# A change to a kernel

A Trainium2 kernel in Tile for eight cores. Each change is traced through the code before it is run; then its result is given, and at the end why.

## The inputs

From the reference program:

~~~python
D_MODEL = 1024
BATCH = 1
SEQ = 256
DEPTH = 1
D_MIX = D_MODEL
N_MIXERS = 4
GROUP_W = D_MIX // N_MIXERS
CONF_KERNEL = 31
CONF_GROUPS = 4
GN_EPS = 1e-5
SCONV_KERNEL = 3
ATT_HEADS = 4
HEAD_DIM = GROUP_W // ATT_HEADS
MOBA_BLOCK = 256
MOBA_TOP_K = 3
Q_BLOCK = 128
LRU_BLOCKS = 4
LRU_BLOCK_W = GROUP_W // LRU_BLOCKS
LRU_CONV = 4
LRU_C = 8.0
D_FF = 4 * D_MODEL
RMS_EPS = 1e-6
CONF_COLS = 2 * GROUP_W
SC_COLS = 3 * GROUP_W
ATT_COLS = 3 * GROUP_W
LRU_COLS = 2 * GROUP_W
IN_COLS = CONF_COLS + SC_COLS + ATT_COLS + LRU_COLS
kernel_name = "hybrid_parallel_groups_moba_rglru_conv"
_drawn_inputs = setup_float32
def setup_float32(seed: int = 0) -> dict:
    key = jax.random.key(0)
    ks = jax.random.split(key, 24)
    f32 = jnp.float32
    def nrm(k, shape, scale):
        return jax.random.normal(k, shape, f32) * scale
    def gain(k, shape):
        return 1.0 + 0.05 * jax.random.normal(k, shape, f32)
    u = jax.random.uniform(ks[20], (DEPTH, GROUP_W), f32, 0.9, 0.999)
    base = u ** (1.0 / LRU_C)
    lru_lam = jnp.log(base) - jnp.log1p(-base)
    return {
        "x": jax.random.normal(ks[0], (BATCH, SEQ, D_MODEL), f32),
        "pre_mix_g": gain(ks[1], (DEPTH, D_MODEL)),
        "w_in": nrm(ks[2], (DEPTH, D_MODEL, IN_COLS), D_MODEL ** -0.5),
        "conf_dw_w": nrm(ks[3], (DEPTH, CONF_KERNEL, GROUP_W), CONF_KERNEL ** -0.5),
        "conf_dw_b": nrm(ks[4], (DEPTH, GROUP_W), 0.02),
        "conf_gn_g": gain(ks[5], (DEPTH, GROUP_W)),
        "conf_gn_b": nrm(ks[6], (DEPTH, GROUP_W), 0.02),
        "sconv_w": nrm(ks[7], (DEPTH, SCONV_KERNEL, GROUP_W), SCONV_KERNEL ** -0.5),
        "lru_conv_w": nrm(ks[8], (DEPTH, LRU_CONV, GROUP_W), LRU_CONV ** -0.5),
        "lru_conv_b": nrm(ks[9], (DEPTH, GROUP_W), 0.02),
        "lru_wa": nrm(ks[10], (DEPTH, LRU_BLOCKS, LRU_BLOCK_W, LRU_BLOCK_W), LRU_BLOCK_W ** -0.5),
        "lru_ba": nrm(ks[11], (DEPTH, GROUP_W), 0.02),
        "lru_wx": nrm(ks[12], (DEPTH, LRU_BLOCKS, LRU_BLOCK_W, LRU_BLOCK_W), LRU_BLOCK_W ** -0.5),
        "lru_bx": nrm(ks[13], (DEPTH, GROUP_W), 0.02),
        "lru_lam": lru_lam,
        "w_out": nrm(ks[14], (DEPTH, D_MIX, D_MODEL), D_MIX ** -0.5),
        "post_mix_g": gain(ks[15], (DEPTH, D_MODEL)),
        "pre_mlp_g": gain(ks[16], (DEPTH, D_MODEL)),
        "mlp_w1": nrm(ks[17], (DEPTH, D_MODEL, D_FF), D_MODEL ** -0.5),
        "mlp_w2": nrm(ks[18], (DEPTH, D_FF, D_MODEL), D_FF ** -0.5),
        "post_mlp_g": gain(ks[19], (DEPTH, D_MODEL)),
    }
def setup_float32(seed=0):
    import zlib
    import numpy as np
    out = dict(_drawn_inputs(seed))
    spreads = {}
    factors = {'conf_dw_b': 3.614, 'conf_gn_b': 7.267, 'lru_ba': 59.076, 'lru_bx': 35.296}
    for name, (base, spread) in spreads.items():
        noise = np.random.default_rng([zlib.crc32(name.encode()), seed]).standard_normal(out[name].shape)
        drawn = base * np.exp(spread * noise) if base else spread * noise
        out[name] = __import__('jax').numpy.asarray(drawn.astype(out[name].dtype))
    for name, factor in factors.items():
        out[name] = (out[name] * factor).astype(out[name].dtype)
    return out
def setup_inputs():
    return {k: jnp.asarray(v).astype(jnp.bfloat16) for k, v in setup_float32(0).items()}
~~~

## The kernel

This version passes the check below. Parts that the changes do not touch are left out, as marked.

~~~python
import concourse.bass as bass
from concourse import mybir
from concourse.libnrt import ArmIdentity, PhysicalAddress
from concourse.replica_groups import get_dma_mask_from_physical, logical_to_physical_core_id
E = mybir.EngineType
AF = mybir.ActivationFunctionType
OP = mybir.AluOpType
AX = mybir.AxisListType
BF = mybir.dt.bfloat16
F32 = mybir.dt.float32
GROUPS = [list(range(8))]
_RANK = [ArmIdentity(k, n=128).logical % 8 for k in range(128)]
ALIKE = [x for x in range(1, 128) if all(_RANK[k] == _RANK[k ^ x] for k in range(128))]
ARM_ENGINES = [E.PE, E.DVE, E.Activation, E.Pool, E.SP]
NEG = -1.0e30
LN1P = [.9999964239, -.4998741238, .3317990258, -.2407338084, .1676540711, -.0953293897, .0360884937, -.0064535442]
def input_shard_spec():
    a8 = ("core_a", "core_b", "hbm")
    g4 = ("core_a", "core_b")
    vec = (None, g4)
    return {
        "conf_dw_w": (None, None, g4), "conf_dw_b": vec, "conf_gn_g": vec, "conf_gn_b": vec,
        "sconv_w": (None, None, g4), "lru_conv_w": (None, None, g4), "lru_conv_b": vec,
        "lru_wa": (None, g4, None, None), "lru_ba": vec, "lru_wx": (None, g4, None, None),
        "lru_bx": vec, "lru_lam": vec,
        "mlp_w1": (None, None, a8), "mlp_w2": (None, a8, None),
    }
def kernel(tc, ins, outs):
    nc = tc.nc
    V, S, P, T, SY = nc.vector, nc.scalar, nc.gpsimd, nc.tensor, nc.sync
    x = ins["x"][0]
    w_in = ins["w_in"][0]
    with tc.sbuf_pool(name="sb", bufs=1) as sb, tc.psum_pool(name="ps", bufs=1) as pp:
        def st(name, shape, dt=BF):
            return sb.tile(shape, dt, name=name)
        bank = [pp.tile([128, 512], F32, name=f"bank{i}") for i in range(8)]
        def pbf(i):
            return bank[i][:].bitcast(BF)
        xt = st("xt", [128, 2, 1024])
        wt = st("wt", [128, 8, 320])
# ... lines 41 to 43 left out
        hT = st("hT", [128, 8, 256])
        sqj = st("sqj", [128, 1024])
        sqk = st("sqk", [128, 1024])
        ident = st("ident", [128, 128])
        ones = st("ones", [128, 256])
        tri = st("tri", [128, 128])
        rows = st("rows", [8, 128])
        gcol = st("gcol", [128, 8], F32)
        ss = st("ss", [128, 2], F32)
        mhalf = st("mhalf", [128, 2], F32)
        ss2 = st("ss2", [128, 2], F32)
        rst = st("rst", [128, 2], F32)
        diag = st("diag", [128, 2, 128])
        rbc = st("rbc", [128, 256], F32)
# ... lines 58 to 65 left out
        gall = st("gall", [4, 3, 256])
# ... lines 67 to 70 left out
        epsn = st("epsn", [128, 1], F32)
        crow = st("crow", [64, 64])
        crov = st("crov", [8, 64])
        crol = st("crol", [8, 64])
        vcol = st("vcol", [128, 16], F32)
        brow = st("brow", [64, 128])
        zf = st("zf", [128, 128], F32)
        cp = st("cp", [128, 128], F32)
        lamc = st("lamc", [64, 1])
        ln_ = st("ln_", [64, 8], F32)
        ccol = st("ccol", [128, 64], F32)
        ctap = st("ctap", [128, 32])
        cmat = st("cmat", [128, 64])
        hsel = st("hsel", [128, 2])
        lconv = st("lconv", [128, 16, 64])
        sdiag = st("sdiag", [128, 3, 64])
        ua = st("ua", [128, 256])
        ub = st("ub", [128, 256])
        uc = st("uc", [128, 256])
        zb = st("zb", [128, 288])
        th = st("th", [128, 256])
        sq = st("sq", [128, 128])
        bc = st("bc", [128, 4], F32)
        gv = st("gv", [128, 2], F32)
        gr = st("gr", [128, 2], F32)
# ... lines 96 to 106 left out
        gs = st("gs", [128, 128])
        g1 = st("g1", [128, 128])
        g2 = st("g2", [128, 128])
        g3 = st("g3", [128, 128])
        gg = st("gg", [128, 128])
        wld = st("wld", [64, 2, 64])
        wab = st("wab", [128, 2, 128])
        qa = st("qa", [128, 256])
        ka = st("ka", [128, 256])
        pe_ = st("pexp", [128, 384])
        pt = st("ptT", [128, 384])
        vv = st("vv", [128, 2, 64])
        nm = st("nm", [128, 2], F32)
        sm = st("sm", [128, 2], F32)
        rsm = st("rsm", [128, 2], F32)
        sp = st("sp", [128, 4], F32)
        rsl = st("rsl", [128, 2, 32])
        gate = st("gate", [128, 16])
        dmy = st("dmy", [128, 2], F32)
        def warm(n, w=256):
            for _ in range(n):
                T.matmul(bank[7][:, 0:w], lhsT=ones[:, 0:128], rhs=ones[:, 0:w], start=True, stop=True)
        with tc.manual_schedule(engines={E.PE, E.DVE, E.Activation, E.Pool, E.SP}):
            V.memset(ones[:], 1.0)
            V.memset(crow[:], 0.0)
            V.memset(crov[:], 0.0)
            V.memset(crol[:], 0.0)
            V.memset(dmy[:], 1.0)
            V.memset(epsn[:], 1e-6)
            V.memset(mhalf[:], -0.5)
            V.memset(zb[:], 0.0)
            SY.dma_start(out=xt[:, 0, :], in_=x[0:128, :])
            S.dma_start(out=xt[:, 1, :], in_=x[128:256, :])
            P.dma_start(out=rows[:], in_=ins["pre_mix_g"][0].rearrange("(k p) -> k p", p=128))
            S.dma_start(out=crow[0:31, :], in_=ins["conf_dw_w"][0])
            S.activation(dmy[:, 0:1], dmy[:, 0:1], AF.Exp)
            pid = SY.partition_id()
            wk = w_in.rearrange("(k p) f -> p k f", p=128)
            wtv = wt[:].rearrange("p k (i f) -> p k i f", i=5)
            base = (pid // 2) * 64
            kd = pid % 2
            first = base + kd * 2048
            second = base + 768 + (1 - kd) * 512
            third = base + 512 + (1 - kd) * 1280
            for i, off in enumerate((first, first + 256, second, second + 256, third)):
                SY.dma_start(out=wtv[:, :, i], in_=wk[:, :, bass.ds(off, 64)])
            P.affine_select(out=ident[:], in_=ones[:, 0:128], pattern=[[-1, 128]], compare_op=OP.is_equal,
                            fill=0.0, base=0, channel_multiplier=1)
            P.dma_start(out=lamc[:], in_=ins["lru_lam"][0].unsqueeze(1))
            P.dma_start(out=crow[32:36, :], in_=ins["lru_conv_w"][0])
            for i, nme in enumerate(["lru_conv_b", "lru_ba", "lru_bx"]):
                P.dma_start(out=crol[i:i + 1, :], in_=ins[nme][:, :])
            SY.dma_start(out=wld[:, 0, :], in_=ins["lru_wa"][0, 0])
            SY.dma_start(out=wld[:, 1, :], in_=ins["lru_wx"][0, 0])
            for i, nme in enumerate(["conf_dw_b", "conf_gn_g", "conf_gn_b"]):
                SY.dma_start(out=crov[i:i + 1, :], in_=ins[nme][:, :])
            SY.dma_start(out=crol[4:7, :], in_=ins["sconv_w"][0])
            wov = ins["w_out"][0].rearrange("(i g c) d -> i c g d", i=4, g=4)
            wod = wo[:].rearrange("p (g s) d -> p s g d", s=2)
            for g_ in range(0, 4, 2):
                for s_, m_, i_ in ((0, 0, 0), (0, 1, 2), (1, 0, 3), (1, 1, 1)):
                    SY.dma_start(out=wod[64 * m_:64 * m_ + 64, s_, g_:g_ + 2], in_=wov[i_, :, g_:g_ + 2])
            w1v = ins["mlp_w1"][0].rearrange("(k p) f -> p k f", p=128)
            w2v = ins["mlp_w2"][0].rearrange("(k p) f -> p k f", p=128)
            for i, nme in enumerate(["post_mix_g", "pre_mlp_g", "post_mlp_g"]):
                SY.dma_start(out=gall[:, i, :], in_=ins[nme][0].rearrange("(j f) -> j f", j=4))
            SY.dma_start(out=gate[:, 0:8], in_=wo[:, 7, 0:8])
            for k in (0, 2, 4, 6, 1, 3, 5, 7):
                SY.dma_start(out=w1[:, k, :], in_=w1v[:, k, :])
            for j in range(4):
                V.tensor_copy(gsel[:, 32 * j:32 * j + 32], ident[0:4, j:j + 1].to_broadcast([4, 32]))
            warm(12)
            for aid in tc.SwitchCoreId([E.PE, E.DVE, E.Activation, E.Pool], n=128, alike=ALIKE):
                r = aid.logical % 8
                g, kind = r // 2, r % 2
                def vcols(src):
                    for hh in range(2):
                        T.transpose(pbf(6)[hh * 64:hh * 64 + 64, 512:520], src[:], ident[0:8, 0:8])
                def vcopy():
                    V.tensor_copy(vcol[:, 0:8], pbf(6)[:, 512:520])
                V.memset(rsl[:], 0.0)
                for t in range(2):
                    V.tensor_copy(rsl[:, t, 16 * t:16 * t + 16], ident[:, 16 * r:16 * r + 16])
                if kind == 0:
                    V.memset(cmat[:], -1.0 / 64)
# ... lines 192 to 194 left out
                    V.memset(hsel[64:128, 1:2], 1.0 / 64)
                    V.tensor_tensor(cmat[0:64, :], cmat[0:64, :], ident[0:64, 0:64], op=OP.add)
                    V.tensor_tensor(cmat[64:128, :], cmat[64:128, :], ident[64:128, 64:128], op=OP.add)
                else:
                    V.memset(wab[:], 0.0)
                    V.memset(zf[:], 0.0)
                for t in range(2):
                    V.scalar_tensor_tensor(sqk[:, 0:512], xt[:, t, 0:512], 1.0, xt[:, t, 0:512], op0=OP.mult, op1=OP.mult,
                                           accum_out=ss[:, t:t + 1])
                    S.activation(sqj[:, 0:512], xt[:, t, 512:1024], AF.Square, accum_out=ss2[:, t:t + 1])
                for t in range(2):
                    if t == 1:
                        T.transpose(pbf(5)[:, 0:8], rows[:], ident[0:8, 0:8])
                    for k in (0, 4, 1, 5, 2, 6, 3, 7):
                        b, o = k // 4, (k % 4) * 256
                        T.transpose(pbf(b)[:, o + t * 128:o + t * 128 + 128], xt[:, t, k * 128:(k + 1) * 128], ident[:])
                V.tensor_tensor(ss[:], ss[:], ss2[:], op=OP.add)
                V.tensor_copy(gcol[:], pbf(5)[:, 0:8])
                V.tensor_scalar(rst[:], ss[:], 1.0 / 1024, 1e-6, op0=OP.mult, op1=OP.add)
                P.tensor_tensor(rst[:], rst[:], mhalf[:], op=OP.pow)
                if kind == 0:
                    P.memset(tri[:], 0.0)
                    P.affine_select(out=tri[:], in_=tri[:], pattern=[[-1, 128]], compare_op=OP.is_ge,
                                    fill=NEG, base=0, channel_multiplier=1)
                    P.memset(qa[64:65, :], 2.0 ** (-2.0 * (g + 1)))
                    P.iota(ka[64:65, :], pattern=[[1, 256]], base=0, channel_multiplier=0,
                           allow_small_or_imprecise_dtypes=True)
                else:
                    S.activation(ln_[:, 0:1], lamc[:], AF.Abs)
                    S.activation(ln_[:, 1:2], ln_[:, 0:1], AF.Exp, scale=-1.0)
                    P.tensor_scalar(ln_[:, 3:4], lamc[:], -4.0, 0.0, op0=OP.mult, op1=OP.max)
                    P.tensor_scalar(ln_[:, 2:3], ln_[:, 1:2], 4.0 * LN1P[7], 4.0 * LN1P[6], op0=OP.mult, op1=OP.add)
                    for a_ in LN1P[5::-1]:
                        P.tensor_scalar(ln_[:, 2:3], ln_[:, 2:3], ln_[:, 1:2], 4.0 * a_, op0=OP.mult, op1=OP.add)
                    for hh in range(2):
                        P.tensor_scalar(sp[hh * 64:hh * 64 + 64, 0:1], ln_[:, 2:3], ln_[:, 1:2], ln_[:, 3:4],
                                        op0=OP.mult, op1=OP.add)
                for k in range(4):
                    V.tensor_scalar(hT[:, k, :], pbf(0)[:, k * 256:k * 256 + 256], gcol[:, k:k + 1], None, op0=OP.mult)
                    S.activation(hT[:, 4 + k, :], pbf(1)[:, k * 256:k * 256 + 256], AF.Copy, scale=gcol[:, 4 + k:5 + k])
                for hh in range(2):
                    T.transpose(pbf(6)[hh * 64:hh * 64 + 64, 0:64], crow[:], ident[0:64, 0:64])
                for j in range(4):
                    for t in range(2):
                        T.matmul(bank[7][32 * j:32 * j + 32, 256:512], lhsT=rsl[:, t, :],
                                 rhs=xt[:, t, 256 * j:256 * j + 256], start=t == 0, stop=t == 1,
                                 tile_position=(0, 32 * j))
                psA, psB = bank[2][:, 0:256], bank[3][:, 0:256]
                for t in range(2):
                    V.tensor_scalar(diag[:, t, :], ident[:], rst[:, t:t + 1], None, op0=OP.mult)
                V.tensor_copy(ccol[:], pbf(6)[:, 0:64])
                for i, k in enumerate((0, 4, 1, 5, 2, 6, 3, 7)):
                    T.matmul(psA, lhsT=wt[:, k, 0:128], rhs=hT[:, k, :], start=i == 0, stop=i == 7)
                    if i == 5:
                        for t in range(2):
                            T.matmul(bank[5][:, t * 128:t * 128 + 128], lhsT=ones[:, 0:128], rhs=diag[:, t, :],
                                     start=True, stop=True)
                S.copy(rbc[:], bank[5][:, 0:256])
                if kind == 0:
                    V.tensor_scalar(ctap[0:64, 0:31], ccol[0:64, 0:31], 0.5, None, op0=OP.mult)
                    V.tensor_scalar(ctap[64:128, 0:30], ccol[64:128, 1:31], 0.5, None, op0=OP.mult)
                    tapv = ctap[:].rearrange("p (i two) -> p i two", two=2)
                    for hf in range(2):
                        P.tensor_tensor(lconv[:, 8 * hf:8 * hf + 8, :], cmat[:].unsqueeze(1).to_broadcast([128, 8, 64]),
                                        tapv[:, 8 * hf:8 * hf + 8, 0:1].to_broadcast([128, 8, 64]), op=OP.mult)
                    V.tensor_tensor(ua[:], psA, rbc[:], op=OP.mult)
                    S.activation(th[0:64, :], ua[64:128, :], AF.Tanh, scale=0.5)
                    for k in range(8):
                        T.matmul(psB, lhsT=wt[:, k, 128:256], rhs=hT[:, k, :], start=k == 0, stop=k == 7)
                    V.scalar_tensor_tensor(qa[0:64, :], psB[0:64, :], 0.125, rbc[0:64, :], op0=OP.mult, op1=OP.mult)
                    V.scalar_tensor_tensor(zb[0:64, 30:286], th[0:64, :], 1.0, ua[0:64, :], op0=OP.add, op1=OP.mult)
                    V.tensor_copy(zb[64:128, 29:285], zb[0:64, 30:286])
                    vcols(crov)
                    for t in range(2):
                        for k in range(8):
                            T.matmul(bank[4][:, t * 64:t * 64 + 64], lhsT=hT[:, k, t * 128:t * 128 + 128],
                                     rhs=wt[:, k, 256:320], start=k == 0, stop=k == 7)
                    V.tensor_tensor(ka[0:64, :], psB[64:128, :], rbc[64:128, :], op=OP.mult)
                    vcopy()
                    V.tensor_copy(brow[:], vcol[0:64, 0:1].to_broadcast([64, 128]))
                    V.tensor_scalar(bc[:, 1:3], vcol[:, 1:3], 0.5, None, op0=OP.mult)
                    psc = bank[0][:, 0:128]
                    for i in range(16):
                        for hh in range(2):
                            T.matmul(bank[0][hh * 64:hh * 64 + 64, 0:128], lhsT=lconv[:, i, :],
                                     rhs=zb[:, 2 * i + 128 * hh:2 * i + 128 * hh + 128], start=i == 0, stop=False)
                    for hh in range(2):
                        T.matmul(bank[0][hh * 64:hh * 64 + 64, 0:128], lhsT=cmat[0:64, :], rhs=brow[:],
                                 start=False, stop=True)
                    s0, s1 = bank[1][:, 0:128], bank[2][:, 0:256]
                    T.matmul(s0, lhsT=qa[0:65, 0:128], rhs=ka[0:65, 0:128], start=True, stop=False)
                    T.matmul(s0, lhsT=ident[:], rhs=tri[:], start=False, stop=True)
                    T.matmul(s1, lhsT=qa[0:65, 128:256], rhs=ka[0:65, :], start=True, stop=False)
                    T.matmul(bank[2][:, 128:256], lhsT=ident[:], rhs=tri[:], start=False, stop=True)
                    S.activation(sq[:], psc, AF.Square)
                    V.tensor_reduce(nm[:, 0:1], s0, axis=AX.X, op=OP.max, negate=True)
                    T.matmul(bank[5][:, 300:302], lhsT=sq[:], rhs=hsel[:], start=True, stop=True)
                    V.tensor_scalar(gv[:], bank[5][:, 300:302], 1e-5, None, op0=OP.add)
                    P.tensor_tensor(gr[:], gv[:], mhalf[:], op=OP.pow)
                    V.tensor_reduce(nm[:, 1:2], s1, axis=AX.X, op=OP.max, negate=True)
                    S.activation(pe_[:, 0:128], s0, AF.Exp, bias=nm[:, 0:1], accum_out=sm[:, 0:1])
                    S.copy(f1[:], psc)
                    S.activation(pe_[:, 128:384], s1, AF.Exp, bias=nm[:, 1:2], accum_out=sm[:, 1:2])
                    for t in range(2):
                        V.tensor_scalar(vv[:, t, :], bank[4][:, t * 64:t * 64 + 64], rst[:, t:t + 1], None, op0=OP.mult)
                    warm(8)
                    for hh in range(2):
                        V.tensor_scalar(diag[:, hh, :], ident[:], gr[:, hh:hh + 1], None, op0=OP.mult)
                    for hh in range(2):
                        T.matmul(bank[5][hh * 64:hh * 64 + 64, 0:128], lhsT=ones[:, 0:64], rhs=diag[:, hh, :],
                                 start=True, stop=True)
                    V.reciprocal(rsm[:], sm[:])
                    V.tensor_scalar(pe_[:, 0:128], pe_[:, 0:128], rsm[:, 0:1], None, op0=OP.mult)
                    V.tensor_scalar(pe_[:, 128:384], pe_[:, 128:384], rsm[:, 1:2], None, op0=OP.mult)
                    for t in range(3):
                        T.transpose(pbf(2)[:, t * 128:t * 128 + 128], pe_[:, t * 128:t * 128 + 128], ident[:])
                    V.tensor_tensor(f2[:], f1[:], bank[5][:, 0:128], op=OP.mult)
                    S.activation(f3[:], f2[:], AF.Tanh, scale=bc[:, 1:2], bias=bc[:, 2:3])
                    V.tensor_copy(pt[:], pbf(2)[:, 0:384])
                    pso = bank[3][64:128, 0:256]
                    warm(2)
                    T.matmul(pso, lhsT=vv[:, 0, :], rhs=pt[:, 0:256], start=True, stop=False)
                    T.matmul(bank[3][64:128, 128:256], lhsT=vv[:, 1, :], rhs=pt[:, 256:384], start=False, stop=True)
                    V.tensor_scalar(f4[:], f2[:], bc[:, 1:2], bc[:, 2:3], op0=OP.mult, op1=OP.add)
                    S.copy(y[64:128, :], pso)
                    for hh in range(2):
                        q = slice(hh * 64, hh * 64 + 64)
                        V.scalar_tensor_tensor(y[0:64, hh * 128:hh * 128 + 128], f3[q, :], 1.0, f4[q, :],
                                               op0=OP.add, op1=OP.mult)
                    S.activation(dmy[:, 1:2], dmy[:, 1:2], AF.Sqrt)
                else:
                    for i in range(2):
                        V.tensor_scalar(lconv[0:64, i, :], ident[0:64, 0:64], ccol[0:64, 32 + 2 * i:33 + 2 * i],
                                        None, op0=OP.mult)
                        V.tensor_scalar(lconv[64:128, i, :], ident[64:128, 64:128], ccol[64:128, 33 + 2 * i:34 + 2 * i],
                                        None, op0=OP.mult)
                    V.tensor_tensor(zb[0:64, 3:259], psA[0:64, :], rbc[0:64, :], op=OP.mult)
                    V.tensor_copy(zb[64:128, 2:258], zb[0:64, 3:259])
                    for k in range(4):
                        T.matmul(psB, lhsT=wt[:, k, 128:256], rhs=hT[:, k, :], start=k == 0, stop=k == 7)
                    vcols(crol)
                    vcopy()
                    for hh in range(2):
                        q = slice(hh * 64, hh * 64 + 64)
                        V.tensor_copy(wab[q, :, q], wld[:])
                    V.tensor_scalar(bc[:, 0:2], vcol[:, 1:3], 0.5, None, op0=OP.mult)
                    for hh in range(2):
                        V.tensor_tensor(gs[hh * 64:hh * 64 + 64, :], psA[64:128, hh * 128:hh * 128 + 128],
                                        rbc[64:128, hh * 128:hh * 128 + 128], op=OP.mult)
                    for hh in range(2):
                        for i in range(2):
                            T.matmul(bank[6][hh * 64:hh * 64 + 64, 128:256], lhsT=lconv[:, i, :],
                                     rhs=zb[:, 2 * i + 128 * hh:2 * i + 128 * hh + 128], start=i == 0, stop=i == 1)
                    S.activation(xc[:], bank[6][:, 128:256], AF.Identity, bias=vcol[:, 0:1])
                    for k in range(4, 8):
                        T.matmul(psB, lhsT=wt[:, k, 128:256], rhs=hT[:, k, :], start=k == 0, stop=k == 7)
                    T.matmul(bank[0][:, 0:128], lhsT=wab[:, 0, :], rhs=xc[:], start=True, stop=True)
                    T.matmul(bank[0][:, 128:256], lhsT=wab[:, 1, :], rhs=xc[:], start=True, stop=True)
                    P.tensor_tensor(g1[:], gs[:], gs[:], op=OP.mult)
                    P.tensor_scalar(g1[:], g1[:], 0.044715, 1.0, op0=OP.mult, op1=OP.add)
                    P.tensor_tensor(g2[:], g1[:], gs[:], op=OP.mult)
                    V.tensor_tensor(ub[64:128, :], psB[0:64, :], rbc[0:64, :], op=OP.mult)
                    S.activation(tr[:], bank[0][:, 0:128], AF.Tanh, scale=0.5, bias=bc[:, 0:1])
                    S.activation(ti[:], bank[0][:, 128:256], AF.Tanh, scale=0.5, bias=bc[:, 1:2])
                    V.tensor_scalar(h0[:], tr[:], 1.0, sp[:, 0:1], op0=OP.add, op1=OP.mult)
                    S.activation(f0[:], h0[:], AF.Exp, scale=-1.0)
                    S.activation(f1[:], h0[:], AF.Tanh)
                    S.activation(g3[:], g2[:], AF.Tanh, scale=0.7978845608028654)
                    pss, ps3 = bank[1][64:128, 0:256], bank[4][64:128, 0:256]
                    for k in range(8):
                        T.matmul(ps3, lhsT=wt[:, k, 256:320], rhs=hT[:, k, :], start=k == 0, stop=k == 7)
                    V.tensor_tensor(uc[64:128, :], psB[64:128, :], rbc[64:128, :], op=OP.mult)
                    V.scalar_tensor_tensor(f5[:], ti[:], 1.0, xc[:], op0=OP.add, op1=OP.mult)
                    V.tensor_tensor(th[64:128, :], ub[64:128, :], uc[64:128, :], op=OP.mult)
                    V.tensor_tensor(f2[:], f0[:], f0[:], op=OP.mult)
                    V.scalar_tensor_tensor(f3[:], f2[:], 1.0, f1[:], op0=OP.add, op1=OP.mult)
                    S.activation(f4[:], f3[:], AF.Sqrt, scale=0.0625)
                    for i in range(3):
                        V.tensor_scalar(sdiag[64:128, i, :], ident[64:128, 64:128], vcol[64:128, 4 + i:5 + i],
                                        None, op0=OP.mult)
                    V.tensor_tensor_scan(cp[64:128, :], f0[64:128, :], zf[64:128, :], 1.0, op0=OP.mult, op1=OP.add)
                    T.matmul(pss, lhsT=sdiag[64:128, 2, :], rhs=th[64:128, :], start=True, stop=False)
                    T.matmul(bank[1][64:128, 1:256], lhsT=sdiag[64:128, 1, :], rhs=th[64:128, 0:255], start=False, stop=False)
                    T.matmul(bank[1][64:128, 2:256], lhsT=sdiag[64:128, 0, :], rhs=th[64:128, 0:254], start=False, stop=True)
                    warm(8)
                    V.scalar_tensor_tensor(gg[:], g3[:], 1.0, gs[:], op0=OP.add, op1=OP.mult)
                    V.tensor_tensor(ub[64:128, :], ps3, rbc[64:128, :], op=OP.mult)
                    V.tensor_tensor(cp[64:128, :], cp[64:128, :], gg[64:128, :], op=OP.mult)
                    V.tensor_tensor(y[64:128, :], pss, ub[64:128, :], op=OP.mult)
                    V.tensor_tensor(f2[:], f4[:], f5[:], op=OP.mult)
                    V.tensor_tensor_scan(h0[:], f0[:], f2[:], 0.0, op0=OP.mult, op1=OP.add)
# ... lines 386 to 472 left out
            V.scalar_tensor_tensor(n2[:, 2:3], n2[:, 1:2], 1e-6, n2[:, 1:2], op0=OP.mult, op1=OP.mult)
            def chain(t, pairs, b, bs):
                for (i, j, o) in pairs:
                    T.matmul(bank[b][32 * j:32 * j + 32, 0:256], lhsT=rsel[:, t, :], rhs=red[i][:, o:o + 256],
                             start=True, stop=True, tile_position=(0, 32 * j))
                psz = bank[b][:, 0:256]
                with nc.allow_low_precision(reason="quarter sums in bf16"):
                    S.activation(junk[:], psz, AF.Square, accum_out=n1[:, 2 + t:3 + t])
                V.tensor_tensor(zg[:, t, :], psz, gpo[:], op=OP.mult)
                T.matmul(bank[bs][:, 0:1], lhsT=bsel[:], rhs=n1[:, 2 + t:3 + t], start=True, stop=True)
                S.activation(n2[:, 4 + t:5 + t], bank[bs][:, 0:1], AF.Sqrt, bias=n2[:, 2:3])
                V.reciprocal(n2[:, 4 + t:5 + t], n2[:, 4 + t:5 + t])
                V.scalar_tensor_tensor(ov[:, t, :], zg[:, t, :], n2[:, 4 + t:5 + t], x2[:], op0=OP.mult, op1=OP.add)
            outv = outs[0][0].rearrange("(t p) f -> t p f", t=2)
            def finish(cc, t):
                for arm in tc.SwitchCoreId([E.Pool, E.SP], n=128):
                    me = arm.logical % 8
# ... lines 490 to 537 left out
~~~

## The check

Each version is built for the chip and then run in the instruction-level simulator with its race detector on. The run must end, and the outputs must be finite and agree with the reference within bounds. A version can fail by a data race, a semaphore race, a deadlock, NaN or inf, wrong values, a read of memory that it has not written, or a refusal by the build. The simulator fills memory that was never written with NaN and refuses most reads of bytes that still belong to an earlier tile. Tile gives a tile its slot at its first write; tiles of one tag take their slots in the order in which the code first writes them, while other ready work may be reordered; a deadlock over slots is found when the kernel is built.

## Change 1, to the kernel above

~~~diff
--- before.py
+++ after.py
@@ -76,6 +76,10 @@
         brow = st("brow", [64, 128])
         zf = st("zf", [128, 128], F32)
         cp = st("cp", [128, 128], F32)
+        crs = st("crs", [8, 64])
+        coef = st("coef", [64, 8], F32)
+        rstb = st("rstb", [128, 2])
+        grb = st("grb", [128, 2])
         lamc = st("lamc", [64, 1])
         ln_ = st("ln_", [64, 8], F32)
         ccol = st("ccol", [128, 64], F32)
@@ -119,6 +123,7 @@
         nm = st("nm", [128, 2], F32)
         sm = st("sm", [128, 2], F32)
         rsm = st("rsm", [128, 2], F32)
+        est = st("est", [64, 4], F32)
         sp = st("sp", [128, 4], F32)
         rsl = st("rsl", [128, 2, 32])
         gate = st("gate", [128, 16])
@@ -131,13 +136,16 @@
             V.memset(crow[:], 0.0)
             V.memset(crov[:], 0.0)
             V.memset(crol[:], 0.0)
+            V.memset(crs[:], 0.0)
+            for i in range(8):
+                V.memset(coef[:, 4 * (i % 2) + i // 2:4 * (i % 2) + i // 2 + 1], 4.0 * LN1P[i])
             V.memset(dmy[:], 1.0)
             V.memset(epsn[:], 1e-6)
             V.memset(mhalf[:], -0.5)
             V.memset(zb[:], 0.0)
             SY.dma_start(out=xt[:, 0, :], in_=x[0:128, :])
-            S.dma_start(out=xt[:, 1, :], in_=x[128:256, :])
-            P.dma_start(out=rows[:], in_=ins["pre_mix_g"][0].rearrange("(k p) -> k p", p=128))
+            SY.dma_start(out=xt[:, 1, :], in_=x[128:256, :])
+            S.dma_start(out=rows[:], in_=ins["pre_mix_g"][0].rearrange("(k p) -> k p", p=128))
             S.dma_start(out=crow[0:31, :], in_=ins["conf_dw_w"][0])
             S.activation(dmy[:, 0:1], dmy[:, 0:1], AF.Exp)
             pid = SY.partition_id()
@@ -148,34 +156,36 @@
             first = base + kd * 2048
             second = base + 768 + (1 - kd) * 512
             third = base + 512 + (1 - kd) * 1280
-            for i, off in enumerate((first, first + 256, second, second + 256, third)):
+            for i, off in enumerate((first, first + 256, second, second + 256)):
                 SY.dma_start(out=wtv[:, :, i], in_=wk[:, :, bass.ds(off, 64)])
+            SY.dma_start(out=wld[:, 0, :], in_=ins["lru_wa"][0, 0])
+            SY.dma_start(out=wld[:, 1, :], in_=ins["lru_wx"][0, 0])
+            SY.dma_start(out=wtv[:, :, 4], in_=wk[:, :, bass.ds(third, 64)])
             P.affine_select(out=ident[:], in_=ones[:, 0:128], pattern=[[-1, 128]], compare_op=OP.is_equal,
                             fill=0.0, base=0, channel_multiplier=1)
+            P.dma_start(out=crow[32:36, :], in_=ins["lru_conv_w"][0])
             P.dma_start(out=lamc[:], in_=ins["lru_lam"][0].unsqueeze(1))
-            P.dma_start(out=crow[32:36, :], in_=ins["lru_conv_w"][0])
             for i, nme in enumerate(["lru_conv_b", "lru_ba", "lru_bx"]):
                 P.dma_start(out=crol[i:i + 1, :], in_=ins[nme][:, :])
-            SY.dma_start(out=wld[:, 0, :], in_=ins["lru_wa"][0, 0])
-            SY.dma_start(out=wld[:, 1, :], in_=ins["lru_wx"][0, 0])
-            for i, nme in enumerate(["conf_dw_b", "conf_gn_g", "conf_gn_b"]):
-                SY.dma_start(out=crov[i:i + 1, :], in_=ins[nme][:, :])
-            SY.dma_start(out=crol[4:7, :], in_=ins["sconv_w"][0])
+            for i, nme in enumerate(["post_mix_g", "pre_mlp_g", "post_mlp_g"]):
+                P.dma_start(out=gall[:, i, :], in_=ins[nme][0].rearrange("(j f) -> j f", j=4))
             wov = ins["w_out"][0].rearrange("(i g c) d -> i c g d", i=4, g=4)
             wod = wo[:].rearrange("p (g s) d -> p s g d", s=2)
             for g_ in range(0, 4, 2):
                 for s_, m_, i_ in ((0, 0, 0), (0, 1, 2), (1, 0, 3), (1, 1, 1)):
                     SY.dma_start(out=wod[64 * m_:64 * m_ + 64, s_, g_:g_ + 2], in_=wov[i_, :, g_:g_ + 2])
+                    if g_ == 0 and i_ == 0:
+                        for i, nme in enumerate(["conf_dw_b", "conf_gn_g", "conf_gn_b"]):
+                            SY.dma_start(out=crov[i:i + 1, :], in_=ins[nme][:, :])
+                        SY.dma_start(out=crs[0:3, :], in_=ins["sconv_w"][0])
             w1v = ins["mlp_w1"][0].rearrange("(k p) f -> p k f", p=128)
             w2v = ins["mlp_w2"][0].rearrange("(k p) f -> p k f", p=128)
-            for i, nme in enumerate(["post_mix_g", "pre_mlp_g", "post_mlp_g"]):
-                SY.dma_start(out=gall[:, i, :], in_=ins[nme][0].rearrange("(j f) -> j f", j=4))
             SY.dma_start(out=gate[:, 0:8], in_=wo[:, 7, 0:8])
             for k in (0, 2, 4, 6, 1, 3, 5, 7):
                 SY.dma_start(out=w1[:, k, :], in_=w1v[:, k, :])
             for j in range(4):
                 V.tensor_copy(gsel[:, 32 * j:32 * j + 32], ident[0:4, j:j + 1].to_broadcast([4, 32]))
-            warm(12)
+            warm(10)
             for aid in tc.SwitchCoreId([E.PE, E.DVE, E.Activation, E.Pool], n=128, alike=ALIKE):
                 r = aid.logical % 8
                 g, kind = r // 2, r % 2
@@ -202,16 +212,28 @@
                     V.scalar_tensor_tensor(sqk[:, 0:512], xt[:, t, 0:512], 1.0, xt[:, t, 0:512], op0=OP.mult, op1=OP.mult,
                                            accum_out=ss[:, t:t + 1])
                     S.activation(sqj[:, 0:512], xt[:, t, 512:1024], AF.Square, accum_out=ss2[:, t:t + 1])
+                hb = [(0, k) for k in range(4)] + [(1, k) for k in range(3)] + [(4, 0)]
                 for t in range(2):
-                    if t == 1:
-                        T.transpose(pbf(5)[:, 0:8], rows[:], ident[0:8, 0:8])
-                    for k in (0, 4, 1, 5, 2, 6, 3, 7):
-                        b, o = k // 4, (k % 4) * 256
+                    for k in range(8):
+                        if t == 1 and k == 0:
+                            T.transpose(pbf(5)[:, 0:8], rows[:], ident[0:8, 0:8])
+                        b, o = hb[k][0], hb[k][1] * 256
                         T.transpose(pbf(b)[:, o + t * 128:o + t * 128 + 128], xt[:, t, k * 128:(k + 1) * 128], ident[:])
+                if kind == 1:
+                    S.activation(ln_[:, 0:1], lamc[:], AF.Abs)
+                    S.activation(ln_[:, 1:2], ln_[:, 0:1], AF.Exp, scale=-1.0)
+                V.tensor_copy(gcol[:], pbf(5)[:, 0:8])
                 V.tensor_tensor(ss[:], ss[:], ss2[:], op=OP.add)
-                V.tensor_copy(gcol[:], pbf(5)[:, 0:8])
+                def dve_ht(k):
+                    b, o = hb[k][0], hb[k][1] * 256
+                    V.tensor_scalar(hT[:, k, :], pbf(b)[:, o:o + 256], gcol[:, k:k + 1], None, op0=OP.mult)
+                dve_ht(0)
                 V.tensor_scalar(rst[:], ss[:], 1.0 / 1024, 1e-6, op0=OP.mult, op1=OP.add)
-                P.tensor_tensor(rst[:], rst[:], mhalf[:], op=OP.pow)
+                P.tensor_tensor(rstb[:], rst[:], mhalf[:], op=OP.pow)
+                for k in (1, 2, 3, 7):
+                    dve_ht(k)
+                for k in (4, 5, 6):
+                    S.activation(hT[:, k, :], pbf(1)[:, (k - 4) * 256:(k - 4) * 256 + 256], AF.Copy, scale=gcol[:, k:k + 1])
                 if kind == 0:
                     P.memset(tri[:], 0.0)
                     P.affine_select(out=tri[:], in_=tri[:], pattern=[[-1, 128]], compare_op=OP.is_ge,
@@ -220,18 +242,16 @@
                     P.iota(ka[64:65, :], pattern=[[1, 256]], base=0, channel_multiplier=0,
                            allow_small_or_imprecise_dtypes=True)
                 else:
-                    S.activation(ln_[:, 0:1], lamc[:], AF.Abs)
-                    S.activation(ln_[:, 1:2], ln_[:, 0:1], AF.Exp, scale=-1.0)
+                    P.tensor_tensor(ln_[:, 2:3], ln_[:, 1:2], ln_[:, 1:2], op=OP.mult)
+                    P.tensor_scalar(est[:, 0:4], coef[:, 4:8], ln_[:, 1:2], None, op0=OP.mult)
+                    P.tensor_tensor(est[:, 0:4], est[:, 0:4], coef[:, 0:4], op=OP.add)
                     P.tensor_scalar(ln_[:, 3:4], lamc[:], -4.0, 0.0, op0=OP.mult, op1=OP.max)
-                    P.tensor_scalar(ln_[:, 2:3], ln_[:, 1:2], 4.0 * LN1P[7], 4.0 * LN1P[6], op0=OP.mult, op1=OP.add)
-                    for a_ in LN1P[5::-1]:
-                        P.tensor_scalar(ln_[:, 2:3], ln_[:, 2:3], ln_[:, 1:2], 4.0 * a_, op0=OP.mult, op1=OP.add)
-                    for hh in range(2):
-                        P.tensor_scalar(sp[hh * 64:hh * 64 + 64, 0:1], ln_[:, 2:3], ln_[:, 1:2], ln_[:, 3:4],
+                    for a_ in (2, 1, 0):
+                        P.tensor_scalar(est[:, a_:a_ + 1], est[:, a_ + 1:a_ + 2], ln_[:, 2:3], est[:, a_:a_ + 1],
                                         op0=OP.mult, op1=OP.add)
-                for k in range(4):
-                    V.tensor_scalar(hT[:, k, :], pbf(0)[:, k * 256:k * 256 + 256], gcol[:, k:k + 1], None, op0=OP.mult)
-                    S.activation(hT[:, 4 + k, :], pbf(1)[:, k * 256:k * 256 + 256], AF.Copy, scale=gcol[:, 4 + k:5 + k])
+                    for hh in range(2):
+                        P.tensor_scalar(sp[hh * 64:hh * 64 + 64, 0:1], est[:, 0:1], ln_[:, 1:2], ln_[:, 3:4],
+                                        op0=OP.mult, op1=OP.add)
                 for hh in range(2):
                     T.transpose(pbf(6)[hh * 64:hh * 64 + 64, 0:64], crow[:], ident[0:64, 0:64])
                 for j in range(4):
@@ -240,15 +260,13 @@
                                  rhs=xt[:, t, 256 * j:256 * j + 256], start=t == 0, stop=t == 1,
                                  tile_position=(0, 32 * j))
                 psA, psB = bank[2][:, 0:256], bank[3][:, 0:256]
-                for t in range(2):
-                    V.tensor_scalar(diag[:, t, :], ident[:], rst[:, t:t + 1], None, op0=OP.mult)
                 V.tensor_copy(ccol[:], pbf(6)[:, 0:64])
-                for i, k in enumerate((0, 4, 1, 5, 2, 6, 3, 7)):
+                for i, k in enumerate((0, 1, 4, 2, 3, 5, 7, 6)):
                     T.matmul(psA, lhsT=wt[:, k, 0:128], rhs=hT[:, k, :], start=i == 0, stop=i == 7)
-                    if i == 5:
+                    if i == 3:
                         for t in range(2):
-                            T.matmul(bank[5][:, t * 128:t * 128 + 128], lhsT=ones[:, 0:128], rhs=diag[:, t, :],
-                                     start=True, stop=True)
+                            T.matmul(bank[5][:, t * 128:t * 128 + 128], lhsT=rstb[:, t:t + 1].to_broadcast([128, 128]),
+                                     rhs=ident[:], start=True, stop=True)
                 S.copy(rbc[:], bank[5][:, 0:256])
                 if kind == 0:
                     V.tensor_scalar(ctap[0:64, 0:31], ccol[0:64, 0:31], 0.5, None, op0=OP.mult)
@@ -261,10 +279,10 @@
                     S.activation(th[0:64, :], ua[64:128, :], AF.Tanh, scale=0.5)
                     for k in range(8):
                         T.matmul(psB, lhsT=wt[:, k, 128:256], rhs=hT[:, k, :], start=k == 0, stop=k == 7)
-                    V.scalar_tensor_tensor(qa[0:64, :], psB[0:64, :], 0.125, rbc[0:64, :], op0=OP.mult, op1=OP.mult)
                     V.scalar_tensor_tensor(zb[0:64, 30:286], th[0:64, :], 1.0, ua[0:64, :], op0=OP.add, op1=OP.mult)
                     V.tensor_copy(zb[64:128, 29:285], zb[0:64, 30:286])
-                    vcols(crov)
+                    V.tensor_copy(rst[:], rstb[:])
+                    V.scalar_tensor_tensor(qa[0:64, :], psB[0:64, :], 0.125, rbc[0:64, :], op0=OP.mult, op1=OP.mult)
                     for t in range(2):
                         for k in range(8):
                             T.matmul(bank[4][:, t * 64:t * 64 + 64], lhsT=hT[:, k, t * 128:t * 128 + 128],
@@ -278,6 +296,8 @@
                         for hh in range(2):
                             T.matmul(bank[0][hh * 64:hh * 64 + 64, 0:128], lhsT=lconv[:, i, :],
                                      rhs=zb[:, 2 * i + 128 * hh:2 * i + 128 * hh + 128], start=i == 0, stop=False)
+                        if i == 8:
+                            vcols(crov)
                     for hh in range(2):
                         T.matmul(bank[0][hh * 64:hh * 64 + 64, 0:128], lhsT=cmat[0:64, :], rhs=brow[:],
                                  start=False, stop=True)
@@ -290,7 +310,7 @@
                     V.tensor_reduce(nm[:, 0:1], s0, axis=AX.X, op=OP.max, negate=True)
                     T.matmul(bank[5][:, 300:302], lhsT=sq[:], rhs=hsel[:], start=True, stop=True)
                     V.tensor_scalar(gv[:], bank[5][:, 300:302], 1e-5, None, op0=OP.add)
-                    P.tensor_tensor(gr[:], gv[:], mhalf[:], op=OP.pow)
+                    P.tensor_tensor(grb[:], gv[:], mhalf[:], op=OP.pow)
                     V.tensor_reduce(nm[:, 1:2], s1, axis=AX.X, op=OP.max, negate=True)
                     S.activation(pe_[:, 0:128], s0, AF.Exp, bias=nm[:, 0:1], accum_out=sm[:, 0:1])
                     S.copy(f1[:], psc)
@@ -299,10 +319,8 @@
                         V.tensor_scalar(vv[:, t, :], bank[4][:, t * 64:t * 64 + 64], rst[:, t:t + 1], None, op0=OP.mult)
                     warm(8)
                     for hh in range(2):
-                        V.tensor_scalar(diag[:, hh, :], ident[:], gr[:, hh:hh + 1], None, op0=OP.mult)
-                    for hh in range(2):
-                        T.matmul(bank[5][hh * 64:hh * 64 + 64, 0:128], lhsT=ones[:, 0:64], rhs=diag[:, hh, :],
-                                 start=True, stop=True)
+                        T.matmul(bank[5][hh * 64:hh * 64 + 64, 0:128], lhsT=grb[:, hh:hh + 1].to_broadcast([128, 64]),
+                                 rhs=ident[:], start=True, stop=True)
                     V.reciprocal(rsm[:], sm[:])
                     V.tensor_scalar(pe_[:, 0:128], pe_[:, 0:128], rsm[:, 0:1], None, op0=OP.mult)
                     V.tensor_scalar(pe_[:, 128:384], pe_[:, 128:384], rsm[:, 1:2], None, op0=OP.mult)
@@ -330,47 +348,46 @@
                                         None, op0=OP.mult)
                     V.tensor_tensor(zb[0:64, 3:259], psA[0:64, :], rbc[0:64, :], op=OP.mult)
                     V.tensor_copy(zb[64:128, 2:258], zb[0:64, 3:259])
-                    for k in range(4):
-                        T.matmul(psB, lhsT=wt[:, k, 128:256], rhs=hT[:, k, :], start=k == 0, stop=k == 7)
-                    vcols(crol)
-                    vcopy()
-                    for hh in range(2):
-                        q = slice(hh * 64, hh * 64 + 64)
-                        V.tensor_copy(wab[q, :, q], wld[:])
-                    V.tensor_scalar(bc[:, 0:2], vcol[:, 1:3], 0.5, None, op0=OP.mult)
-                    for hh in range(2):
-                        V.tensor_tensor(gs[hh * 64:hh * 64 + 64, :], psA[64:128, hh * 128:hh * 128 + 128],
-                                        rbc[64:128, hh * 128:hh * 128 + 128], op=OP.mult)
                     for hh in range(2):
                         for i in range(2):
                             T.matmul(bank[6][hh * 64:hh * 64 + 64, 128:256], lhsT=lconv[:, i, :],
                                      rhs=zb[:, 2 * i + 128 * hh:2 * i + 128 * hh + 128], start=i == 0, stop=i == 1)
+                    vcols(crol)
+                    vcopy()
                     S.activation(xc[:], bank[6][:, 128:256], AF.Identity, bias=vcol[:, 0:1])
-                    for k in range(4, 8):
-                        T.matmul(psB, lhsT=wt[:, k, 128:256], rhs=hT[:, k, :], start=k == 0, stop=k == 7)
+                    for hh in range(2):
+                        V.tensor_tensor(gs[hh * 64:hh * 64 + 64, :], psA[64:128, hh * 128:hh * 128 + 128],
+                                        rbc[64:128, hh * 128:hh * 128 + 128], op=OP.mult)
+                    V.tensor_scalar(bc[:, 0:2], vcol[:, 1:3], 0.5, None, op0=OP.mult)
+                    for hh in range(2):
+                        q = slice(hh * 64, hh * 64 + 64)
+                        V.tensor_copy(wab[q, :, q], wld[:])
                     T.matmul(bank[0][:, 0:128], lhsT=wab[:, 0, :], rhs=xc[:], start=True, stop=True)
                     T.matmul(bank[0][:, 128:256], lhsT=wab[:, 1, :], rhs=xc[:], start=True, stop=True)
-                    P.tensor_tensor(g1[:], gs[:], gs[:], op=OP.mult)
-                    P.tensor_scalar(g1[:], g1[:], 0.044715, 1.0, op0=OP.mult, op1=OP.add)
-                    P.tensor_tensor(g2[:], g1[:], gs[:], op=OP.mult)
-                    V.tensor_tensor(ub[64:128, :], psB[0:64, :], rbc[0:64, :], op=OP.mult)
+                    for k in range(8):
+                        T.matmul(psB, lhsT=wt[:, k, 128:256], rhs=hT[:, k, :], start=k == 0, stop=k == 7)
+                    S.activation(g1[:], gs[:], AF.Square)
+                    V.scalar_tensor_tensor(g2[:], g1[:], 1.0 / 0.044715, gs[:], op0=OP.add, op1=OP.mult)
                     S.activation(tr[:], bank[0][:, 0:128], AF.Tanh, scale=0.5, bias=bc[:, 0:1])
                     S.activation(ti[:], bank[0][:, 128:256], AF.Tanh, scale=0.5, bias=bc[:, 1:2])
                     V.tensor_scalar(h0[:], tr[:], 1.0, sp[:, 0:1], op0=OP.add, op1=OP.mult)
                     S.activation(f0[:], h0[:], AF.Exp, scale=-1.0)
                     S.activation(f1[:], h0[:], AF.Tanh)
-                    S.activation(g3[:], g2[:], AF.Tanh, scale=0.7978845608028654)
+                    S.activation(g3[:], g2[:], AF.Tanh, scale=0.7978845608028654 * 0.044715)
                     pss, ps3 = bank[1][64:128, 0:256], bank[4][64:128, 0:256]
                     for k in range(8):
                         T.matmul(ps3, lhsT=wt[:, k, 256:320], rhs=hT[:, k, :], start=k == 0, stop=k == 7)
+                    T.transpose(pbf(6)[64:128, 600:608], crs[:], ident[0:8, 0:8])
+                    V.tensor_tensor(ub[64:128, :], psB[0:64, :], rbc[0:64, :], op=OP.mult)
                     V.tensor_tensor(uc[64:128, :], psB[64:128, :], rbc[64:128, :], op=OP.mult)
                     V.scalar_tensor_tensor(f5[:], ti[:], 1.0, xc[:], op0=OP.add, op1=OP.mult)
                     V.tensor_tensor(th[64:128, :], ub[64:128, :], uc[64:128, :], op=OP.mult)
                     V.tensor_tensor(f2[:], f0[:], f0[:], op=OP.mult)
                     V.scalar_tensor_tensor(f3[:], f2[:], 1.0, f1[:], op0=OP.add, op1=OP.mult)
                     S.activation(f4[:], f3[:], AF.Sqrt, scale=0.0625)
+                    V.tensor_copy(vcol[64:128, 8:16], pbf(6)[64:128, 600:608])
                     for i in range(3):
-                        V.tensor_scalar(sdiag[64:128, i, :], ident[64:128, 64:128], vcol[64:128, 4 + i:5 + i],
+                        V.tensor_scalar(sdiag[64:128, i, :], ident[64:128, 64:128], vcol[64:128, 8 + i:9 + i],
                                         None, op0=OP.mult)
                     V.tensor_tensor_scan(cp[64:128, :], f0[64:128, :], zf[64:128, :], 1.0, op0=OP.mult, op1=OP.add)
                     T.matmul(pss, lhsT=sdiag[64:128, 2, :], rhs=th[64:128, :], start=True, stop=False)
~~~

### Trace

1. Hunks in order.
   - New tiles `crs`, `coef`, `rstb`, `grb`, then `est`.
   - Memsets of `crs` and `coef`; the `xt`/`rows` loads change queue.
   - `wld` moves ahead of the fifth `wt` slice. `gall` moves to the Pool queue. `sconv_w` goes to `crs[0:3]` instead of `crol[4:7]`; `crov` loads later. `warm(10)`.
   - `hb` places the transposes of x: banks 0, 1 and 4.
   - The power writes bf16 `rstb`; `dve_ht` splits the scaling of hT.
   - The lru polynomial goes through `est`/`coef`.
   - The row broadcast into bank 5 uses `rstb` broadcast against `ident`; `diag` is dropped.
   - Kind 0: `rst` is refilled from `rstb`; `vcols(crov)` (PE to bank 6) moves into the 16-trip convolution loop.
   - Kind 0: `grb` replaces `gr` and `diag`.
   - Kind 1: convolution before `vcols(crol)`; psB in one run; g1/g2 on ACT and DVE; `crs` transposed into bank 6; `vcol[64:128, 8:16]`.

2. Does `coef` hold the right terms? Column `4*(i%2)+i//2`: i=0 gives 0, i=1 gives 4, i=6 gives 3, i=7 gives 7. So columns 0..3 hold 4·a0, 4·a2, 4·a4, 4·a6 and columns 4..7 hold the odd ones. `est[j]` becomes 4(a_2j + a_2j+1·t), with t in `ln_[:,1:2]`. The loop `(2, 1, 0)` computes est[2]=est[3]·t²+est[2], and so on down to est[0], where t² is `ln_[:,2:3]`, written just before. The last line gives est0·t + `ln_[:,3:4]`, the old polynomial. All operands are SBUF on Pool, fp32, in partitions 0..63, and both pointer scalars are fp32. Values agree.

3. Do the transposes in `hb` fit and stay apart? k=0..3 are bank 0, bf16 offsets 0, 256, 512, 768, ending at 1024, one 2 KiB bank. k=4..6 are bank 1 at 0, 256, 512. k=7 is bank 4 at 0..255. DVE reads banks 0 and 4 (`for k in (1, 2, 3, 7)` after `dve_ht(0)`), ACT reads bank 1 with `(k - 4) * 256`. The two readers never share a bank, so the collision rule the Trainium skill gives for two engines on one bank and quadrant is not met here. `gcol` is copied before `dve_ht(0)`. Bank 4 is next written by `wt[:, k, 256:320]` matmuls, which come on PE after the psA matmuls, and those need all of hT, including the k=7 read. Closed.

4. Is the broadcast right? `lhsT=rstb[:, t:t+1].to_broadcast([128, 128])`, `rhs=ident[:]`: out[m,n] = Σp rstb[p]·ident[p,n] = rstb[n], for each m. Formerly ones·diag gave the same. Both operands are bf16 SBUF, and the output is 128 columns of bank 5. A column step of 0 is within the -1023..1024 range stated for the fast weight load. `gcol` has read the bank 5 columns already, and psA's fourth trip needs hT made from `gcol`. `grb` likewise gives 64 rows by 128 columns. `grb` comes from `gv`, filled from bank 5 columns 300..301.

5. Does `rst` still hold the right number for `vv`? `rst` now holds the mean square plus epsilon; in kind 0, `V.tensor_copy(rst[:], rstb[:])` overwrites it before `rst[:, t:t + 1]` scales `vv`. In kind 1 no printed line reads `rst` later; lines 386 to 472 are left out and are not guessed at.

6. Kind 1, bank 6. Convolution output is fp32 columns 128..255 (bf16 256..511), `vcols` bf16 512..519, `crs` bf16 600..607: disjoint. Each convolution group (i=0 start, i=1 stop) is finished before the `vcols(crol)` transposes clear bits, and clearing leaves data. `vcopy()` follows `vcols(crol)` in code; the activation for `xc` takes `bias=vcol[:, 0:1]`, so its read of bank 6 comes after DVE's. The `crs` transpose comes after the wab matmuls, which need `xc`, so ACT has left bank 6. `sdiag` reads `vcol[64:128, 8 + i:9 + i]`, taps 0..2 from `crs[0:3]`, with the remaining five rows zero by memset. Agrees with the old 4+i.

7. GELU: g2=(gs²+1/0.044715)·gs, and the scale is multiplied by 0.044715, giving 0.79788·(gs+0.044715·gs³). Same value. `wab` is filled by DVE before its matmuls in code, and zeroed earlier for kind 1. psB now runs 0..7 with start at k=0 and stop at 7 without interruption.

8. Kind 0, bank 6. The old order was `vcols(crov)`, the value matmuls, `ka`, then `vcopy()`. In the new code, `vcols(crov)` stands under `if i == 8:` inside the loop `for i in range(16):`. Does `vcopy()` move along with it? The hunk of `rst`/`qa` ends at the bank 4 matmul, and the next hunk starts inside the convolution loop. The lines between are unchanged: `ka`, then `vcopy()`, then `brow`, then `bc[:, 1:3]`, then `psc = bank[0][:, 0:128]`, then the loop. So in code order `vcopy()` reads `pbf(6)[:, 512:520]` first, and the PE writes those bytes at trip 8 of the later loop.

9. Are these bytes written by anything before? For a kind 0 core, the printed writes to bank 6 are the `crow` transposes, `pbf(6)[..., 0:64]`, bf16 columns 0..63. Columns 512..519 are fp32 columns 256..259; no printed line reaches them before `vcopy()`. The `warm` matmuls write bank 7. The kind 1 arm writes 512:520, but on other cores. The omitted lines 41 to 43 and 58 to 106 stand among tile declarations; 192 to 194 stand among the `cmat`/`hsel` memsets.

10. Could the dependency tracking set it right? `vcopy()` is traced ahead of the write, so the edge derived is write-after-read: the transpose waits for the copy, not the reverse. DVE keeps its order under the manual schedule. So there is no race and no cycle: `brow` depends only on the copy, the 16 trips depend on `lconv` and `zb`, and the bias matmul comes after the loop.

11. What follows from the read? The bytes are NaN-filled and unwritten. `vcol[:, 0:8]` would take them, `brow` would broadcast column 0, and `cmat[0:64]`·`brow` would add NaN to the whole of `psc`; `bc` would also be bad. The written `crov` columns land in bank 6 afterwards and no kind 0 line printed reads them.

12. Remaining places: the `crov` DMAs still complete before the transpose through the tracked write. `gall` on Pool has the same shape [4,256] per slice. The new tiles add well under 1 KiB per partition. None of these fails.

13. Weighing. The one fault found is certain on every schedule and on every kind 0 core: the copy out of bank 6 precedes the only write of its bytes. The read of unwritten PSUM is met first; NaN would be its consequence. The forecast is a refusal at that read, with NaN as the second possibility for the reported class.

Verdict before the run: it reads memory that it has not written, or goes out of bounds (chance of passing: 4 in 100).

### Result

The version read memory that it had not written, or went out of bounds.

~~~text
concourse.bass_interp.WorkerFailure: Worker process crashed during simulation: 1 (exit code 1), 3 (exit code 1), 5 (exit code 1), 7 (exit code 1)
Worker 1 raised RuntimeError: Attempt to read data for psum tensor bank6_106 (id: 7) accessed memory that's uninitialized
(The other workers' errors are in this exception's `raised`, and on stderr.)
~~~

## Trying a fix

Steps 8 to 11 found this fault. The uninitialized bank6_106 read of worker 1 fits `vcopy()`, traced before `vcols(crov)` at `i == 8`. Workers 1, 3, 5 and 7 are likely the kind 0 cores. The copy and its readers must follow the transpose.

~~~diff
--- before.py
+++ after.py
@@ -289,7 +289,4 @@
                                      rhs=wt[:, k, 256:320], start=k == 0, stop=k == 7)
                     V.tensor_tensor(ka[0:64, :], psB[64:128, :], rbc[64:128, :], op=OP.mult)
-                    vcopy()
-                    V.tensor_copy(brow[:], vcol[0:64, 0:1].to_broadcast([64, 128]))
-                    V.tensor_scalar(bc[:, 1:3], vcol[:, 1:3], 0.5, None, op0=OP.mult)
                     psc = bank[0][:, 0:128]
                     for i in range(16):
@@ -299,4 +296,7 @@
                         if i == 8:
                             vcols(crov)
+                            vcopy()
+                            V.tensor_copy(brow[:], vcol[0:64, 0:1].to_broadcast([64, 128]))
+                            V.tensor_scalar(bc[:, 1:3], vcol[:, 1:3], 0.5, None, op0=OP.mult)
                     for hh in range(2):
                         T.matmul(bank[0][hh * 64:hh * 64 + 64, 0:128], lhsT=cmat[0:64, :], rhs=brow[:],
~~~

Both transposes now fill columns 512..519 on all 128 partitions before the copy, and `brow` is made before the bias matmuls after the loop. The transposes go to bank 6 while the open group is in bank 0, so they clear none of its bits. No tile or wait cycle is added. The remaining risk is a second fault hidden by the crash, such as a left-out reader of `rst` in kind 1 or the bf16 rounding of `rstb`; neither shows in the printed lines. Chance of passing: 83 in 100.

The patched version passed the check.

The run confirms the cure: with the copy, `brow` and `bc` after the transposes at `i == 8`, the check passes; the patched version was not run on a chip. All that the change set out to do is kept. DVE's copy, and with it `brow` and `bc`, now waits for the transposes that stand in trip 8, as the moved `vcols(crov)` requires. The link of the odd workers to kind 0 stays unproven, and the left-out readers of `rst` that the forecast raised were a guess.

## Why change 1 failed

The deciding rule comes from the check: a version can fail by a read of memory that it has not written, and tracking follows the order of the code, so it cannot place a later write before an earlier read. Before the change, `vcols(crov)` stood above `vcopy()` in the kind 0 arm.

A chip would be harmed too (not run). The Trainium skill's page on PSUM says that data persists across executes and reads 0.0 in a fresh process, so the bias and the group-norm gain and offset would be leftover values or zeros.

The trace in hindsight. Steps 8 and 10 decided it, with the finding of step 9 that nothing printed writes those columns earlier; the message and the passing run of the patched version bear out that the copy came before the write of its bytes.

Step 2 is false in "All operands are SBUF on Pool, fp32, in partitions 0..63": `lamc` is declared with the default bf16, and `sp` at `hh` = 1 occupies partitions 64 to 127. Step 9 is false in "58 to 106": the lines left out there are 58 to 65, 67 to 70 and 96 to 106. Neither alters the outcome.

Step 9 rested on a guess about what the left-out lines hold; the result bears it out for bank 6. The crashed workers have odd numbers, while `kind == 0` needs even `r`; the printed lines do not tie worker number to `r`.

To carry over. When a change moves the write of a tile to a later place in the code, find every reader that stayed above it, since the tracker orders by the code as written and will make the write wait for the premature read.
